# A change to a kernel

A Trainium2 kernel in raw Bass. Each change is traced through the code before it is run; then its result is given, and at the end why.

## The inputs

From the reference program:

~~~python
D_MODEL = 1024
BATCH = 1
SEQ = 256
DEPTH = 2
HEAD_DIM = 128
MOBA_HEADS = 4
RET_HEADS = 4
MOBA_BLOCK = 256
MOBA_TOPK = 3
MOBA_QCHUNK = 32
RET_CHUNK = 128
CONV_WIDTH = 3
PEER_HEADS = 8
PEER_NKEYS = 128
PEER_NEXPERTS = PEER_NKEYS * PEER_NKEYS
PEER_TOPK = 16
PEER_DKEY = 256
PEER_TOKCHUNK = 128
ROPE_THETA = 10000.0
EPS = 1e-6
N_EVEN = (DEPTH + 1) // 2
N_ODD = DEPTH // 2
MOBA_W = MOBA_HEADS * HEAD_DIM
RET_W = RET_HEADS * HEAD_DIM
EVEN_SPLITS = (MOBA_W, MOBA_W, MOBA_W, RET_W, RET_W, RET_W, RET_W)
EVEN_IN = sum(EVEN_SPLITS)
EVEN_OUT_IN = MOBA_W + RET_W
DEPTH_2 = 1
CHUNK = 64
N_PREV_CHUNKS = 8
BAND = (N_PREV_CHUNKS + 1) * CHUNK
HEAD_DIM_2 = 64
N_HEADS_ATTN = 8
N_HEADS_RWKV = 8
D_ATTN = N_HEADS_ATTN * HEAD_DIM_2
D_RWKV = N_HEADS_RWKV * HEAD_DIM_2
REL_CLIP = 128
DECAY_LORA = 64
AAA_LORA = 64
MV_LORA = 32
GATE_LORA = 160
N_GROUPS = 4
EXPERTS_PER_GROUP = 8
N_EXPERTS = N_GROUPS * EXPERTS_PER_GROUP
TOP_K_IN_GROUP = 2
D_EXPERT = 256
D_PLE = 256
def setup_inputs(seed=0):
    out = dict(first_inputs(seed))
    for name, value in second_inputs(seed + 1).items():
        if name != "x":
            out[name + "_2"] = value
    return out
def setup_inputs(seed=0):
    import zlib
    import numpy as np
    out = dict(_drawn_inputs(seed))
    spreads = {}
    factors = {'norm_ffn': 3.673,
     'rel_bias_2': 28.765,
     'decay_up_2': 8.0,
     'aaa_base_2': 8.0,
     'k_k_2': 193.057,
     'k_a_2': 8.0,
     'r_k_2': 3.427,
     'gn_g_2': 32.141,
     'gn_b_2': 92.158,
     'w_branch_attn_2': 2.705,
     'router_grp_bias_2': 21.163,
     'router_exp_bias_2': 22.397}
    for name, (base, spread) in spreads.items():
        noise = np.random.default_rng([zlib.crc32(name.encode()), seed]).standard_normal(out[name].shape)
        drawn = base * np.exp(spread * noise) if base else spread * noise
        out[name] = __import__('jax').numpy.asarray(drawn.astype(out[name].dtype))
    for name, factor in factors.items():
        out[name] = (out[name] * factor).astype(out[name].dtype)
    return out
~~~

## The kernel

This version passes the check below. Parts that the changes do not touch are left out, as marked.

~~~python
from contextlib import ExitStack
import numpy as np
import concourse.bass as bass
from concourse import mybir
ALU = mybir.AluOpType
ACT = mybir.ActivationFunctionType
F32 = mybir.dt.float32
F32R = mybir.dt.float32r
BF16 = mybir.dt.bfloat16
U32 = mybir.dt.uint32
AX = mybir.AxisListType.X
P = 128
T = 256
NX = T // P
D = 1024
KD = D // P
RING = 4
PAIR = 2
BLK = 1024
EPS = 1e-6
LN_EPS = 1e-5
GN_EPS = 64e-5
ALPHA = 2.0 ** 0.25
NEG = -1e30
LAYERS = 2
HEADS1 = 4
HD1 = 128
PEER_H = 8
NK = 128
TOPK = 16
HALF = NK // 2
GTOK = 4
PARTS = 3
HEADS2 = 8
HD2 = 64
RW_TILES = 15
CH = 32
NCH = T // CH
GATE_EARLY = 10
NEXP = 32
DEXP = 256
ATT_COLS = 3 * P
STREAM = [("even_qk", 16), ("even_vg", 12), ("even_out", 8)]
# ... lines 44 to 49 left out
BASE, _n = {}, 0
for _name, _k in STREAM:
    BASE[_name] = _n
    _n += _k
FMBASE, _n = {}, 0
for _name, _k in STREAM:
    if _name in ("even_qk", "odd_in", "qk2", "rw2", "gate2") or _name[:6] in ("peer_q", "peer_u"):
        FMBASE[_name] = _n
        _n += _k
WHOLE = ("peer_keys0", "peer_keys1", "branch", "ple_proj")
SPLIT, SPLIT_BLOCKS = {}, []
# ... lines 61 to 64 left out
SPLIT_PLACE = {g: s for s, g in enumerate(SPLIT_BLOCKS)}
def _order(*names):
    return {name: n + 1 for n, name in enumerate(names)}
NORMED = {name: NX * n for name, n in _order("mix0", "cat", "ffn0", "route0", "mix1", "ffn1", "route1", "blk2", "band", "ln0", "comb", "ln1", "ln2").items()}
FM = _order("mix0", "cat", "ffn0", "mix1", "ffn1", "blk2", "band", "til", "rwkv", "mixed", "ln0", "comb", "comb_rest", "ln1")
ROOT = _order("mix0", "ret", "ffn0", "mix1", "ffn1", "final", "ln_in", "kk", "gn", "ln0", "ln1", "ln2")
# ... lines 71 to 75 left out
NVEC = _n
CA, CB, CC = {}, {}, {}
# ... lines 78 to 93 left out
    def put(tab, arr, name, val):
        s, n = tab[name]
        arr[:, s:s + n] = val
# ... lines 97 to 127 left out
def build(nc, dram, out):
    with ExitStack() as ctx:
        def sb(name, cols, dt=F32):
            return ctx.enter_context(nc.sbuf_tensor(name, [P, cols], dt))
        def ps(name, banks):
            return ctx.enter_context(nc.psum_tensor(name, [P, banks, 512], F32))
        def sem(name):
            return ctx.enter_context(nc.semaphore(name))
        ring = ctx.enter_context(nc.sbuf_tensor("ring", [P, RING, BLK], F32))
        resid = ctx.enter_context(nc.sbuf_tensor("resid", [P, NX, D], F32))
        const_a = sb("const_a", CA["all"][1])
        vec = sb("vec", NVEC)
        gains = ctx.enter_context(nc.sbuf_tensor("gains", [P, 2, D], F32))
        whi = ctx.enter_context(nc.sbuf_tensor("whi", [P, PAIR, BLK], F32R))
        wlo = ctx.enter_context(nc.sbuf_tensor("wlo", [P, PAIR, BLK], F32R))
        xh = ctx.enter_context(nc.sbuf_tensor("xh", [P, KD, T], F32R))
        xl = ctx.enter_context(nc.sbuf_tensor("xl", [P, KD, T], F32R))
        mid_hi = ctx.enter_context(nc.sbuf_tensor("mid_hi", [P, 2 * T], F32R))[:, :]
        mid_lo = ctx.enter_context(nc.sbuf_tensor("mid_lo", [P, 2 * T], F32R))[:, :]
        hid_hi, hid_lo = xh[:, 0:RING, :], xl[:, 0:RING, :]
        aux = sb("aux", 9 * NK * GTOK // 2)
        def aux16(off, n):
            return aux[:, off // 2:(off + n) // 2].bitcast(BF16)
# ... lines 151 to 163 left out
        def at(off, *dims):
            n = int(np.prod(dims))
            assert off + n <= NK * T
            v = arena[:, off:off + n]
            if len(dims) == 2:
                v = v.rearrange("p (a b) -> p a b", b=dims[1])
            elif len(dims) == 3:
                v = v.rearrange("p (a b c) -> p a b c", b=dims[1], c=dims[2])
            return v
        def ca(name):
            return const_a[:, CA[name][0]:CA[name][0] + CA[name][1]]
        def cc(name):
            return const_c[:, CC[name][0]:CC[name][0] + CC[name][1]]
        def vcol(name, i, n=1):
            return vec[:, VEC[name] + i:VEC[name] + i + n]
# ... lines 179 to 181 left out
        def cb(name):
            return const_b[:, CB[name][0]:CB[name][0] + CB[name][1]]
# ... lines 184 to 195 left out
        hid = at(0, NK, T)
# ... lines 197 to 284 left out
        acc = ps("acc", 4)
        prod = ps("prod", 2)
        gen = ps("gen", 2)
        landed = [sem(f"landed{i}") for i in range(RING)]
        hi_ready = sem("hi_ready")
        hi_used = sem("hi_used")
        lo_ready = [sem(f"lo_ready{i}") for i in range(PAIR)]
        w_used = sem("w_used")
        fm_out = sem("fm_out")
        acc_out = sem("acc_out")
        gen_mm = sem("gen_mm")
        gen_out = sem("gen_out")
        x_in = sem("x_in")
        small_in = sem("small_in")
        table_b_in = sem("table_b_in")
# ... lines 300 to 326 left out
        low_act = sem("low_act")
        lora_mm = sem("lora_mm")
        lora_out = sem("lora_out")
        logw_ready = sem("logw_ready")
        exp_ready = sem("exp_ready")
        til_ready = sem("til_ready")
        sq_ready = sem("sq_ready")
        scan_mm = sem("scan_mm")
        state_ready = sem("state_ready")
        branch_out = sem("branch_out")
        silu_ready = sem("silu_ready")
        mid_ready = sem("mid_ready")
        comb_mm = sem("comb_mm")
        max_ready = sem("max_ready")
        moe_exp = sem("moe_exp")
        ple_sig = sem("ple_sig")
        v_chain = sem("v_chain")
        a_chain = sem("a_chain")
        out_done = sem("out_done")
        turned = {}
        block = ctx.enter_context(nc.Block())
        @block.sync
        def _(sp):
            def load(g, src, i=0, n=RING):
                if g >= RING:
                    if g - RING in SPLIT_PLACE:
                        s = SPLIT_PLACE[g - RING]
                        sp.wait_ge(lo_ready[s % PAIR], s // PAIR + 1 + n // PAIR * i)
                    else:
                        sp.wait_ge(w_used, g - RING + 1 + n * i)
                sp.dma_start(ring[:, g % RING, :], src).then_inc(landed[g % RING], 16)
            def stream(name, src, n):
                base = BASE[name]
                for b in range(min(n, RING)):
                    load(base + b, src[b])
                whole = n // RING
                if whole > 2:
                    with sp.Fori(0, whole - 1) as i:
                        for j in range(RING):
                            load(base + RING + j, src[RING * i + RING + j], i)
                else:
                    for b in range(RING, RING * whole):
                        load(base + b, src[b])
                for b in range(max(RING, RING * whole), n):
                    load(base + b, src[b])
            for name in ("even_qk", "even_vg", "even_out"):
                stream(name, dram[name], dict(STREAM)[name])
            for layer in range(LAYERS):
                if layer == 1:
                    stream("odd_in", dram["odd_in"], 24)
                    stream("odd_out", dram["odd_out"], 8)
                stream(f"peer_q{layer}", dram[f"peer_q{layer}"], 16)
                stream(f"peer_keys{layer}", dram[f"peer_keys{layer}"], 2)
                stream(f"peer_u{layer}", dram[f"peer_u{layer}"], NK)
                stream(f"peer_v{layer}", dram["peer_v"][layer].rearrange("(a c) d -> c a d", c=NK), NK)
            stream("qk2", dram["qk2"], 8)
            stream("v2", dram["v2"], 4)
            stream("rw2", dram["rw2"], RW_TILES)
            stream("gate2", dram["gate2"], 16)
            for n, name in enumerate(("branch_a", "branch_r")):
                for j in range(4):
                    load(BASE["branch"] + 4 * n + j, dram[name][j])
            stream("out2", dram["out2"], 8)
            g = BASE["moe"]
            for j in range(4):
                load(g + j, (dram["exp_gate"], dram["exp_up"])[j // 2][j % 2])
            def expert(g, e, i):
                for j in range(4):
                    load(g + j, (dram["exp_gate"], dram["exp_up"])[j // 2][2 * e + j % 2], i, 12)
                for j in range(2):
                    load(g + 4 + j, dram["exp_down"][2 * e - 2 + j], i, 12)
            with sp.Fori(0, (NEXP - 2) // 2) as i:
                for j in range(2):
                    expert(g + 4 + 6 * j, 2 * i + 1 + j, i)
            expert(g + 4 + 6 * (NEXP - 2), NEXP - 1, 0)
            for j in range(2):
                load(g + 6 * NEXP - 2 + j, dram["exp_down"][2 * NEXP - 2 + j])
            stream("ple_proj", dram["ple_proj"], 2)
            stream("ple_gate", dram["ple_gate"], 8)
            for x in range(NX):
                sp.wait_ge(normed, NORMED["ln2"] - NX + x + 1)
                sp.dma_start(out.rearrange("a (x p) d -> p (a x) d", p=P)[:, x, :], resid[:, x, :]).then_inc(out_done, 16)
            sp.wait_ge(out_done, 16 * NX)
        @block.gpsimd
        def _(pool):
            def rest(g, s, i=0):
                pool.wait_ge(hi_ready, s + 1 + RING * i)
                if s >= PAIR:
                    pool.wait_ge(w_used, SPLIT_BLOCKS[s - PAIR] + 1 + RING * i)
                pool.tensor_tensor(wlo[:, s % PAIR, :], ring[:, g % RING, :], whi[:, s % PAIR, :].bitcast(F32), ALU.subtract)\
                    .then_inc(lo_ready[s % PAIR], 1)
            def rests(name, n):
                g, s = BASE[name], SPLIT[name]
                for b in range(RING):
                    rest(g + b, s + b)
                if n >= 3 * RING:
                    with pool.Fori(0, n // RING - 1) as i:
                        for j in range(RING):
                            rest(g + RING + j, s + RING + j, i)
# ... lines 426 to 430 left out
            def gain(row, src, used=None):
                if used:
                    pool.wait_ge(normed, NORMED[used])
                pool.dma_start(gains[:, row, :], src.partition_broadcast(P)).then_inc(gain_in[row], 16)
# ... lines 435 to 441 left out
            rests("peer_q0", 16)
            rests("peer_u0", 2 * NK)
            gain(1, dram["norm_ffn"][1], "ffn0")
            rests("odd_in", 32)
            gain(0, dram["ln_in_g"], "mix1")
            rests("peer_q1", 16)
            gain(1, dram["ln_in_b"], "ffn1")
            rests("peer_u1", 2 * NK)
            pool.wait_ge(w_used, BASE["peer_v1"] + NK)
            pool.dma_start(final_gain, dram["final_norm"].partition_broadcast(P)).then_inc(final_in, 16)
            pool.wait_ge(arena_free, 1)
# ... lines 453 to 458 left out
            def norm_gains(n, used):
                gain(0, dram["ln_g"][n], used)
                gain(1, dram["ln_b"][n], used)
# ... lines 462 to 470 left out
        def _(pe):
            gi = [0]
            au = [0]
            def arrive(g):
                pe.wait_ge(landed[g % RING], 16 * (g // RING + 1))
                return ring[:, g % RING, :]
            def gen_bank():
                if gi[0] >= 2:
                    pe.wait_ge(gen_out, gi[0] - 1)
                gi[0] += 1
                return gen[:, (gi[0] - 1) % 2, :]
            def acc_free():
                if au[0]:
                    pe.wait_ge(acc_out, au[0])
                au[0] += 1
            def rounded(s, i, n):
                pe.wait_ge(hi_ready, s + 1 + n * i)
                return whi[:, s % PAIR, :]
            def rest(s, i, n):
                pe.wait_ge(lo_ready[s % PAIR], s // PAIR + 1 + n // PAIR * i)
                return wlo[:, s % PAIR, :]
            def fm_passes(dst, s, i, n):
                w = rounded(s, i, n)
                for k in range(KD):
                    pe.matmul(dst, w[:, k * P:(k + 1) * P], xh[:, k, :], start=(k == 0), stop=False)
                    mm = pe.matmul(dst, w[:, k * P:(k + 1) * P], xl[:, k, :], start=False, stop=False)
                mm.then_inc(hi_used, 1)
                w = rest(s, i, n)
                for k in range(KD):
                    mm = pe.matmul(dst, w[:, k * P:(k + 1) * P], xh[:, k, :], start=False, stop=(k == KD - 1))
                mm.then_inc(w_used, 1)
            def fm_split(name, b, i=0):
                s, f = SPLIT[name] + b, FMBASE[name] + b
                if f >= 2:
                    pe.wait_ge(fm_out, f - 1 + RING * i)
                fm_passes(prod[:, f % 2, 0:T], s, i, RING)
            def tm_block(name, b, kpair, banks):
                s = SPLIT[name] + b
                def rows(w, part, start, stop):
                    for x in range(NX):
                        for k in range(2):
                            mm = pe.matmul(acc[:, banks[x], :], part[:, 2 * kpair + k, x * P:(x + 1) * P],
                                           w[:, k * 512:(k + 1) * 512], start=(start and k == 0), stop=(stop and k == 1))
                    return mm
                w = rounded(s, 0, RING)
                rows(w, xh, kpair == 0, False)
                rows(w, xl, False, False).then_inc(hi_used, 1)
                rows(rest(s, 0, RING), xh, False, kpair == KD // 2 - 1).then_inc(w_used, 1)
            def tm_square(name):
                acc_free()
                for b in range(8):
                    tm_block(name, b, b % 4, (b // 4, 2 + b // 4))
            def turn(src, tiles, name):
                turned[name] = gi[0]
                for x in range(NX):
                    pe.wait_ge(normed, NORMED[name] - NX + x + 1)
                    for q in range(tiles // 4):
                        bank = gen_bank()
                        for k in range(4):
                            mm = pe.transpose(bank[:, k * P:(k + 1) * P], src[:, x, (4 * q + k) * P:(4 * q + k + 1) * P], ident)
                        mm.then_inc(gen_mm, 1)
            def attend_scores(q_of, k_of):
                acc_free()
                for h in range(4):
                    pe.matmul(acc[:, h, 0:P], q_of(h)[:, 0:P], k_of(h)[:, 0:P], start=True, stop=True)
                    pe.matmul(acc[:, h, P:ATT_COLS], q_of(h)[:, P:T], k_of(h), start=True, stop=True).then_inc(att_s, 1)
            def attend_values(soft, turned, p_sb, pT, v_of, width):
                for h in range(4):
                    pe.wait_ge(att_p, soft + h + 1)
                    bank = gen_bank()
                    for b in range(3):
                        mm = pe.transpose(bank[:, b * P:(b + 1) * P], p_sb[:, h, b * P:(b + 1) * P], ident)
                    mm.then_inc(gen_mm, 1)
                for h in range(4):
                    pe.wait_ge(att_pt, turned + h + 1)
                    values(pT, v_of, h, width, h == 3)
            def values(pT, v_of, h, width, last):
                cols_ = slice(h * width, (h + 1) * width)
                pe.matmul(prod[:, 0, cols_], pT[:, h, 0:P], v_of(0, h), start=True, stop=True)
                pe.matmul(prod[:, 1, cols_], pT[:, h, P:2 * P], v_of(0, h), start=True, stop=False)
                mm = pe.matmul(prod[:, 1, cols_], pT[:, h, 2 * P:3 * P], v_of(1, h), start=False, stop=True)
                if last:
                    mm.then_inc(att_o, 1)
# ... lines 554 to 559 left out
            for b in range(12):
# ... lines 561 to 563 left out
                if b < 8:
                    pe.wait_ge(fm_out, 2 * b + 2)
                    pe.matmul(gen_bank(), cb("rot"), qk1[:, 2 * b:2 * b + 2, :].rearrange("p a b -> p (a b)"),
                              start=True, stop=True).then_inc(gen_mm, 1)
# ... lines 568 to 582 left out
            def peer(layer):
# ... lines 584 to 588 left out
                for b in range(2):
                    pe.wait_ge(fm_out, FMBASE[f"peer_q{layer}"] + 8 * (b + 1))
                    w = arrive(BASE[f"peer_keys{layer}"] + b)
                    for x in range(NX):
# ... lines 593 to 599 left out
                    pe.wait_ge(gen_mm, gi[0])
                    pe.nop().then_inc(w_used, 1)
                vs, hb = SPLIT[f"peer_v{layer}"], layer * NK
                tb = 2 * layer * HALF
                def hidden(i, j):
                    fm_split(f"peer_u{layer}", j, i)
                def token_gates(i, j, half):
                    n = tb + half * HALF + j
                    pe.wait_ge(hot_ready, n + 1 + RING * i)
                    if n >= 2:
                        pe.wait_ge(gated, n - 1 + RING * i)
                    for t in range(GTOK):
                        for g in range(PARTS):
                            mm = pe.matmul(gen[:, j % 2, t * HALF:(t + 1) * HALF], hot1[:, j % 2, :, t], hot2[:, j % 2, g, :, t],
                                           start=(g == 0), stop=(g == PARTS - 1))
                    mm.then_inc(tok_mm, 1)
                def down(i, j, first=False, last=False):
                    def value(d, w, h, start, stop):
                        return pe.matmul(acc[:, d // 2, (d % 2) * T:(d % 2 + 1) * T], w[:, d * P:(d + 1) * P], h[:, j % RING, :],
                                         start=start, stop=stop, skip_group_check=True)
# ... lines 620 to 626 left out
                    for d in range(KD):
                        mm = value(d, w, hid_hi, False, last)
                    mm.then_inc(w_used, 1)
                with pe.Fori(0, HALF // RING - 2) as i:
                    for j in range(RING):
# ... lines 632 to 680 left out
            for b in range(4):
                tm_block("v2", b, b, (0, 1))
            pe.wait_ge(fm_out, FMBASE["rw2"])
            def band(r):
                def rows(h, tile):
                    hh = 4 * r + h
                    return qk2[HD2 * (hh % 2):HD2 * (hh % 2 + 1), tile + hh // 2, :]
                return lambda h: rows(h, 0), lambda h: rows(h, 4), \
                    lambda x, h: v2[:, x, (4 * r + h) * HD2:(4 * r + h + 1) * HD2]
            q_of, k_of, v_of = band(0)
            attend_scores(q_of, k_of)
            for b in range(RW_TILES):
                fm_split("rw2", b)
            pe.wait_ge(fm_out, FMBASE["gate2"])
            attend_values(4, 8, sc2, pT2, v_of, HD2)
            q_of, k_of, v_of = band(1)
# ... lines 697 to 715 left out
            def head_sums(src, count):
                pe.wait_ge(sq_ready, count)
                for q in range(2):
                    pe.matmul(gen_bank(), cc("ones64"), src[:, 2 * q:2 * q + 2, :].rearrange("p a b -> p (a b)"),
                              start=True, stop=True).then_inc(gen_mm, 1)
# ... lines 721 to 731 left out
            def by_head(lhs, rhs, x):
                for q in range(2):
                    bank = gen_bank()
                    rows = slice(64 * q, 64 * q + 64)
                    for pr in range(4):
                        mm = pe.matmul(bank[:, pr * P:(pr + 1) * P], lhs[rows, pr, x * P:(x + 1) * P],
                                       rhs[rows, pr, x * P:(x + 1) * P], start=True, stop=True)
                    mm.then_inc(gen_mm, 1)
            def square(lhs, rhs):
                for q in range(2):
                    bank = gen_bank()
                    for u in range(4):
                        mm = pe.matmul(bank[:, u * P:(u + 1) * P], lhs[:, 4 * q + u, :], rhs[:, 4 * q + u, :],
                                       start=True, stop=True)
                    mm.then_inc(gen_mm, 1)
            def all_out():
                pe.wait_ge(gen_out, gi[0])
# ... lines 749 to 825 left out
            def branch(b, dst, src):
                w = arrive(BASE["branch"] + b)
                for f in range(2):
                    for k in range(4):
                        mm = pe.matmul(dst[:, f * T:(f + 1) * T], w[:, (2 * k + f) * P:(2 * k + f + 1) * P],
                                       src[:, k, :], start=(k == 0), stop=(k == 3))
                mm.then_inc(w_used, 1)
            acc_free()
            for j in range(4):
                branch(j, acc[:, j, :], ya_fm)
            pe.wait_ge(fm_ready, FM["rwkv"])
            pe.wait_ge(fm_out, FMBASE["gate2"] + 16)
            for j in range(4):
                if j >= 2:
# ... lines 840 to 851 left out
            es = SPLIT["moe"]
            def up_products(s, e, i=0, first=False, parts=(0, 1)):
                for n in parts:
                    if not first:
                        pe.wait_ge((silu_ready, mid_ready)[n], e + 2 * i)
                    for f in range(2):
                        fm_passes(prod[:, n, f * T:(f + 1) * T], s + 2 * n + f, i, 12)
            def expert_weights(e, i=0):
                pe.matmul(gen[:, 0, 0:T], cc("ones")[0:NEXP, :], comb_d[0:NEXP, e + 2 * i, :], start=True, stop=True)\
                    .then_inc(comb_mm, 1)
# ... lines 862 to 869 left out
            acc_free()
            def expert_down(s, i=0, first=False, last=False):
                for f in range(2):
                    def rows(w, mid, start, stop):
                        for x in range(NX):
                            for n in range(2):
                                mm = pe.matmul(acc[:, 2 * x + n, :], mid[:, f * T + x * P:f * T + (x + 1) * P],
                                               w[:, n * 512:(n + 1) * 512], start=start, stop=stop, skip_group_check=True)
                        return mm
                    w = rounded(s + f, i, 12)
                    rows(w, mid_hi, first and f == 0, False)
                    rows(w, mid_lo, False, False).then_inc(hi_used, 1)
                    rows(rest(s + f, i, 12), mid_hi, False, last and f == 1).then_inc(w_used, 1)
            expert_weights(0)
            up_products(es + 4, 1, parts=(1,))
            expert_weights(1)
            expert_down(es + 8, first=True)
            pe.wait_ge(fm_ready, FM["comb_rest"])
            with pe.Fori(0, (NEXP - 2) // 2) as i:
                for j in range(2):
                    up_products(es + 10 + 6 * j, 2 + j, i)
                    expert_weights(2 + j, i)
                    expert_down(es + 14 + 6 * j, i)
            pe.wait_ge(mid_ready, NEXP)
            expert_down(es + 6 * NEXP - 2, last=True)
            acc_free()
            pe.wait_ge(ple_in, 16)
            for b in range(2):
                w = arrive(BASE["ple_proj"] + b)
                for x in range(NX):
                    for k in range(2):
                        mm = pe.matmul(acc[:, 2 * x + b, :], pT_ple[:, k, x * P:(x + 1) * P], w[:, k * 512:(k + 1) * 512],
                                       start=(k == 0), stop=(k == 1))
                mm.then_inc(w_used, 1)
            turn(resid, KD, "ln1")
            pe.wait_ge(fm_ready, FM["ln1"])
            tm_square("ple_gate")
        @block.scalar
        def _(act):
            def take(name, b, dst, func, **kw):
                act.wait_ge(w_used, BASE[name] + b + 1)
                act.activation(dst, prod[:, (FMBASE[name] + b) % 2, 0:T], func, **kw).then_inc(fm_out, 1)
            def rounded(name, b, i=0, n=RING):
                g, s = BASE[name] + b, SPLIT[name] + b
                act.wait_ge(landed[g % RING], 16 * (g // RING + 1) + 16 * (n // RING) * i)
                if s >= PAIR:
                    act.wait_ge(hi_used, s - PAIR + 1 + n * i)
                    act.wait_ge(lo_ready[s % PAIR], s // PAIR + n // PAIR * i)
                act.activation(whi[:, s % PAIR, :], ring[:, g % RING, :], ACT.Copy).then_inc(hi_ready, 1)
            def round_x(name):
                for n in range(NX * KD // 4):
                    x, q = n // 2, n % 2
                    act.wait_ge(gen_mm, turned[name] + n + 1)
                    act.activation(xh[:, 4 * q:4 * q + 4, x * P:(x + 1) * P],
                                   gen[:, (turned[name] + n) % 2, :].rearrange("p (a b) -> p a b", b=P), ACT.Copy)\
                        .then_inc(x_rounded, 1)
            def rounded_take(name, n, dst, func, then=None, first=0, last=None):
                for b in range(first, last or n):
                    if b + PAIR < n:
                        rounded(name, b + PAIR)
                    elif then:
                        rounded(then, b + PAIR - n)
                    take(name, b, dst(b), func)
            def round_blocks(name, first, last):
                for b in range(first, last):
                    rounded(name, b)
            def root(name, dst, src):
                act.wait_ge(ms_ready, ROOT[name])
                act.activation(dst, src, ACT.Sqrt).then_inc(root_ready, 1)
            def norm_root(name):
                root(name, st[:, 4:6], st[:, 2:4])
            def soft(base, s):
                for h in range(4):
                    act.wait_ge(att_m, base + h + 1)
                    act.activation(s[:, h, 0:P], s[:, h, 0:P], ACT.Exp, bias=st[:, 16 + h:17 + h],
                                   accum_out=st[:, 24 + h:25 + h])
                    act.activation(s[:, h, P:ATT_COLS], s[:, h, P:ATT_COLS], ACT.Exp, bias=st[:, 20 + h:21 + h],
                                   accum_out=st[:, 28 + h:29 + h]).then_inc(att_p, 1)
            act.dma_start(resid[:, :, :], dram["x"].rearrange("a (x p) d -> p (a x) d", p=P)).then_inc(x_in, 16)
            round_blocks("even_qk", 0, PAIR)
            norm_root("mix0")
            round_x("mix0")
            rounded_take("even_qk", 16, lambda b: qk1[:, b, :], ACT.Copy, "even_vg")
            round_blocks("even_vg", PAIR, 10)
            act.wait_ge(w_used, BASE["even_vg"] + 8)
            for n, dst in enumerate((v_moba, v_ret)):
                for x in range(NX):
                    mv = act.activation(dst[:, x, :], acc[:, 2 * n + x, :], ACT.Copy)
            mv.then_inc(acc_out, 1)
            round_blocks("even_vg", 10, 12)
            round_blocks("even_out", 0, PAIR)
            act.wait_ge(w_used, BASE["even_vg"] + 12)
            for x in range(NX):
                mv = act.activation(g_ret[:, x, :], acc[:, x, :], ACT.Silu)
            mv.then_inc(acc_out, 1)
            soft(0, sc1)
            root("ret", st[:, 56:64], st[:, 48:56])
            round_x("cat")
            round_blocks("even_out", PAIR, 8)
            def peer(layer):
                q, u, v = f"peer_q{layer}", f"peer_u{layer}", f"peer_v{layer}"
                round_blocks(q, 0, PAIR)
                norm_root(f"ffn{layer}")
                round_x(f"ffn{layer}")
                rounded_take(q, 16, lambda b: peer_qT[:, b, :], ACT.Copy, u)
                def hidden(i):
                    for j in range(RING):
                        rounded(u, j + PAIR, i)
                        act.wait_ge(w_used, BASE[u] + j + 1 + RING * i)
                        act.activation(hid[:, RING * i + j, :], prod[:, (FMBASE[u] + j) % 2, 0:T], ACT.Gelu).then_inc(fm_out, 1)
                early = 12
                with act.Fori(0, early) as i:
                    hidden(i)
                act.wait_ge(topk_ready, layer + 1)
                act.activation(sel_i[:, 2, :, :], sel_i[:, 2, :, :], ACT.Exp).then_inc(gate_exp, 1)
                with act.Fori(early, NK // RING) as i:
                    hidden(i)
                def chunk(j, i=0):
                    if j >= PAIR:
                        rounded(v, j, i)
                    if j >= RING:
                        act.wait_ge(w_used, BASE[v] + j - RING + 1 + RING * i)
                    act.activation(hid_hi[:, j % RING, :], hid[:, RING * i + j, :], ACT.Copy).then_inc(hh_ready, 1)
                for half in range(2):
                    act.wait_ge(gated, 2 * layer * HALF + (half + 1) * HALF)
                    if half == 0:
                        for j in range(RING):
                            chunk(j)
                    with act.Fori(half * (HALF // RING - 1), (half + 1) * HALF // RING - 1) as i:
                        for j in range(RING):
                            chunk(RING + j, i)
                act.wait_ge(w_used, BASE[v] + NK)
                for n in range(4):
                    mv = act.activation(peer_yT[:, 2 * n:2 * n + 2, :].rearrange("p a b -> p (a b)"), acc[:, n, :], ACT.Copy)
                mv.then_inc(acc_out, 1)
            peer(0)
            round_blocks("odd_in", 0, PAIR)
            norm_root("mix1")
            round_x("mix1")
            rounded_take("odd_in", 24, lambda b: (cv_b, cv_c, cv_h)[b % 3][:, b // 3, :], ACT.Copy, "odd_out")
            round_blocks("odd_out", PAIR, 8)
            peer(1)
            round_blocks("qk2", 0, PAIR)
            norm_root("final")
            norm_root("ln_in")
            round_x("blk2")
            rounded_take("qk2", 8, lambda b: qk2[:, b, :], ACT.Copy, "v2")
            round_blocks("v2", PAIR, 4)
            round_blocks("rw2", 0, PAIR)
            act.wait_ge(w_used, BASE["v2"] + 4)
            for x in range(NX):
                mv = act.activation(v2[:, x, :], acc[:, x, :], ACT.Copy)
            mv.then_inc(acc_out, 1)
            soft(4, sc2)
            rounded_take("rw2", RW_TILES, lambda b: cols[:, b, 1:T + 1], ACT.Copy)
            round_blocks("gate2", 0, PAIR)
            soft(8, sc2)
            act.wait_ge(shifted, 1)
            act.activation(low[0:64, 0, :], low[0:64, 0, :], ACT.Tanh).then_inc(low_act, 1)
            act.activation(low[:, 1:3, :], low[:, 1:3, :], ACT.Sigmoid).then_inc(low_act, 1)
            for n in range(6):
                act.wait_ge(lora_mm, n + 1)
                for j in range(2):
                    f = 2 * (n % 2) + j
                    src = prod[:, n % 2, j * T:(j + 1) * T]
                    if n < 4:
                        dst, base = ((e2, vcol("decay", f)), (aa_fm, vcol("aaa", f)))[n // 2]
# ... lines 1037 to 1041 left out
            gate = lambda b: gates2[b // 2][:, b % 2, :]
            rounded_take("gate2", 16, gate, ACT.Sigmoid, last=4)
            act.wait_ge(logw_ready, 1)
            act.activation(a_til, a_til, ACT.Exp)
# ... lines 1046 to 1054 left out
            def silu(b, e, i=0):
                act.wait_ge(w_used, BASE["moe"] + b + 2 + 12 * i)
                act.activation(h_sig[:, e % 2, :], prod[:, 0, :], ACT.Silu).then_inc(silu_ready, 1)
            round_blocks("moe", PAIR, 4)
            silu(0, 0)
# ... lines 1060 to 1066 left out
            silu(4, 1)
            with act.Fori(0, (NEXP - 2) // 2) as i:
                for j in range(2):
                    for b in range(8 + 6 * j, 14 + 6 * j):
                        rounded("moe", b, i, 12)
                    silu(10 + 6 * j, j, i)
            round_blocks("moe", 6 * NEXP - 4, 6 * NEXP)
            act.wait_ge(w_used, BASE["ple_proj"] + 2)
            for n in range(4):
                mv = act.activation(ple[:, n // 2, (n % 2) * 512:(n % 2 + 1) * 512], acc[:, n, :], ACT.Copy)
# ... lines 1077 to 1080 left out
            round_blocks("ple_gate", PAIR, 8)
            act.wait_ge(w_used, BASE["ple_gate"] + 8)
            for n in range(4):
                mv = act.activation(sig_ple[:, n // 2, (n % 2) * 512:(n % 2 + 1) * 512], acc[:, n, :], ACT.Sigmoid)
# ... lines 1085 to 1087 left out
        def _(dve):
            chain = [0]
            taken = [0]
            def link(ins):
                chain[0] += 1
                ins.then_inc(v_chain, 1)
                dve.wait_ge(v_chain, chain[0])
            def group():
                dve.wait_ge(gen_mm, taken[0] + 1)
                taken[0] += 1
                return gen[:, (taken[0] - 1) % 2, :]
            def wide(ap, axis, n):
                shape = list(ap.shape)
                shape.insert(axis, n)
                return ap.unsqueeze(axis).broadcast_to(shape)
            def rstd(name):
                dve.wait_ge(root_ready, ROOT[name])
                link(dve.reciprocal(st[:, 6:8], st[:, 4:6]))
            def mean_square(eps):
                for x in range(NX):
                    link(dve.tensor_tensor_reduce(ln_sq, resid[:, x, :], resid[:, x, :], 1.0, 0.0, ALU.mult, ALU.add,
                                                  st[:, x:x + 1]))
                dve.tensor_scalar(st[:, 2:4], st[:, 0:2], 1.0 / D, eps, ALU.mult, ALU.add).then_inc(ms_ready, 1)
            def rms_norm(name):
                mean_square(EPS)
                rstd(name)
                row = ("mix0", "ffn0", "mix1", "ffn1").index(name)
                dve.wait_ge(gain_in[row % 2], 16 * (row // 2 + 1))
                for x in range(NX):
                    dve.scalar_tensor_tensor(xn[:, x, :], resid[:, x, :], st[:, 6 + x:7 + x], gains[:, row % 2, :],
                                             ALU.mult, ALU.mult).then_inc(normed, 1)
# ... lines 1119 to 1139 left out
            def take_fm(dst, tiles):
                for x in range(NX):
                    for q in range(tiles // 4):
                        bank = group().rearrange("p (a b) -> p a b", b=P)
                        link2(dve.tensor_copy(dst[:, 4 * q:4 * q + 4, x * P:(x + 1) * P], bank))
                dve.sem_inc(fm_ready, 1)
            def take_split(whole=None):
                for x in range(NX):
                    for q in range(KD // 4):
                        bank = group().rearrange("p (a b) -> p a b", b=P)
                        hi, lo = (t[:, 4 * q:4 * q + 4, x * P:(x + 1) * P] for t in (xh, xl))
                        roundings[0] += 1
                        dve.wait_ge(x_rounded, roundings[0])
                        if whole is not None:
                            dve.tensor_copy(whole[:, 4 * q:4 * q + 4, x * P:(x + 1) * P], bank)
                        link2(dve.tensor_tensor(lo, bank, hi.bitcast(F32), ALU.subtract))
                dve.sem_inc(fm_ready, 1)
            def split_x(src, hi, lo):
                link(dve.tensor_copy(hi, src))
                link(dve.tensor_tensor(lo, src, hi.bitcast(F32), ALU.subtract))
            def link2(ins):
                ins.then_inc(gen_out, 1)
                dve.wait_ge(gen_out, taken[0])
            def add_acc(scale):
                for x in range(NX):
                    c = dve.scalar_tensor_tensor(resid[:, x, :], resid[:, x, :], scale,
                                                 acc[:, 2 * x:2 * x + 2, :].rearrange("p a b -> p (a b)"), ALU.mult, ALU.add)
                c.then_inc(acc_out, 1)
                dve.wait_ge(acc_out, acc_uses[0])
            acc_uses = [0]
            roundings = [0]
            dve.wait_ge(small_in, 32)
            dve.wait_ge(x_in, 16)
            rms_norm("mix0")
            dve.tensor_copy(places, wide(iota, 2, GTOK))
            take_split()
            dve.wait_ge(table_b_in, 16)
            for n in range(8):
                dve.wait_ge(fm_out, 2 * n + 2)
                pair = qk1[:, 2 * n:2 * n + 2, :]
                bank = group().rearrange("p (a b) -> p a b", b=T)
# ... lines 1181 to 1184 left out
            def soft(scores, s, scale, bias_of, mask_band):
                for h in range(4):
                    dve.wait_ge(att_s, scores + h + 1)
                    link(dve.scalar_tensor_tensor(s[:, h, :], acc[:, h, 0:ATT_COLS], scale, bias_of(h), ALU.mult, ALU.add))
                    if h == 3:
                        dve.sem_inc(acc_out, 1)
                    if mask_band:
                        dve.memset(s[0:64, h, 64:P], NEG)
                        link(dve.memset(s[0:64, h, 2 * P + 64:3 * P], NEG))
                    dve.tensor_reduce(st[:, 32 + h:33 + h], s[:, h, 0:P], AX, ALU.max)
                    link(dve.tensor_reduce(st[:, 36 + h:37 + h], s[:, h, P:ATT_COLS], AX, ALU.max))
                    dve.tensor_scalar(st[:, 16 + h:24:4], st[:, 32 + h:40:4], -1.0, None, ALU.mult).then_inc(att_m, 1)
            def probs_T(pT):
                for h in range(4):
                    bank = group()
                    link2(dve.tensor_copy(pT[:, h, :], bank[:, 0:ATT_COLS]))
                    dve.sem_inc(att_pt, 1)
            def take_heads(n, soft_count, dst, width):
                dve.wait_ge(att_p, soft_count)
                link(dve.reciprocal(st[:, 32:40], st[:, 24:32]))
                dve.wait_ge(att_o, n)
                for x in range(NX):
                    c = dve.tensor_tensor(dst(x).rearrange("p (a b) -> p a b", b=width),
                                          prod[:, x, 0:4 * width].rearrange("p (a b) -> p a b", b=width),
                                          wide(st[:, 32 + 4 * x:36 + 4 * x], 2, width), ALU.mult)
                c.then_inc(att_done, 1)
# ... lines 1211 to 1240 left out
            take_split()
            dve.wait_ge(w_used, BASE["even_out"] + 8)
            acc_uses[0] = 5
            add_acc(1.0)
            def top16(vals, idx, src, n):
                for r in range(2):
                    lo = slice(8 * r, 8 * r + 8)
                    for m in range(n):
                        c = dve.max(vals(m)[:, lo], src(m))
                    link(c)
                    for m in range(n):
                        c = dve.max_index(idx(m)[:, lo], vals(m)[:, lo], src(m))
                    if r == 0:
                        for m in range(n):
                            c = dve.match_replace(src(m), vals(m)[:, lo], src(m), -3.0e38)
                    link(c)
# ... lines 1257 to 1272 left out
            def peer(layer):
# ... lines 1274 to 1280 left out
                for x in range(NX):
                    last = route(x)
                last.then_inc(topk_ready, 1)
                dve.wait_ge(gate_exp, layer + 1)
                gate = sel_i[:, 2, :, :].rearrange("p x (h k) -> p (x h) k", k=TOPK)
# ... lines 1286 to 1297 left out
                def chunk_rest(n, i):
                    dve.wait_ge(hh_ready, layer * NK + n + 1 + RING * i)
                    dve.tensor_tensor(hid_lo[:, n % RING, :], hid[:, n + RING * i, :], hid_hi[:, n % RING, :].bitcast(F32),
                                      ALU.subtract).then_inc(hl_ready, 1)
                for half in range(2):
                    before, chained = (2 * layer + half) * HALF, chain[0]
                    def one_hots(n, i=0):
                        tok = bass.ds(GTOK * n + GTOK * RING * i, GTOK)
                        if before + n:
                            dve.wait_ge(hot_ready, before + n + RING * i)
                        dve.tensor_tensor(hot, places[:, half * HALF:(half + 1) * HALF, :], wide(hk[:, 1, tok], 1, HALF),
                                          ALU.is_equal).then_inc(v_chain, 1)
                        dve.tensor_tensor(hot1[:, n % 2, :, :], places, wide(hk[:, 0, tok], 1, NK), ALU.is_equal)
                        dve.wait_ge(v_chain, chained + n + 1 + RING * i)
                        dve.tensor_tensor(hot2[:, n % 2, :, :, :], wide(hot, 1, PARTS), wide(hk[:, 2:2 + PARTS, tok], 2, HALF),
                                          ALU.mult).then_inc(hot_ready, 1)
                    def gate_group(n, i=0):
                        dve.wait_ge(tok_mm, before + n + 1 + RING * i)
                        h = hid[:, half * HALF:(half + 1) * HALF, bass.ds(GTOK * n + GTOK * RING * i, GTOK)]
                        dve.tensor_tensor(h, h, gen[:, n % 2, 0:GTOK * HALF].rearrange("p (t c) -> p c t", c=HALF), ALU.mult)\
                            .then_inc(gated, 1)
                    one_hots(0)
                    dve.wait_ge(fm_out, FMBASE[f"peer_u{layer}"] + (half + 1) * HALF)
                    with dve.Fori(0, HALF // RING - 1) as i:
                        for j in range(RING):
# ... lines 1323 to 1345 left out
            for k in range(KD):
                dve.wait_ge(fm_out, FMBASE["odd_in"] + 3 * k + 3)
                link(dve.tensor_tensor(cv_u[:, k, 2:T + 2], cv_c[:, k, :], cv_h[:, k, :], ALU.mult))
                link(dve.tensor_scalar(cv_y[:, k, :], cv_u[:, k, 0:T], vcol("conv", k), None, ALU.mult))
# ... lines 1350 to 1352 left out
                link(dve.tensor_tensor(cv_z[:, k, :], cv_b[:, k, :], cv_y[:, k, :], ALU.mult))
            dve.wait_ge(w_used, BASE["odd_out"])
            for k in range(0, KD, 2):
                split_x(cv_z[:, k:k + 2, :], xh[:, k:k + 2, :], xl[:, k:k + 2, :])
                dve.sem_inc(conv_out, 1)
            dve.wait_ge(w_used, BASE["odd_out"] + 8)
            acc_uses[0] = 7
            add_acc(1.0)
# ... lines 1361 to 1374 left out
            for n in range(0, RW_TILES, 3):
                dve.wait_ge(fm_out, FMBASE["rw2"] + n + 3)
                v = rkv[:, n:n + 3, :] if n < 12 else low
                link(dve.tensor_tensor(v, cols[:, n:n + 3, 0:T], cols[:, n:n + 3, 1:T + 1], ALU.subtract))
# ... lines 1379 to 1436 left out
            def masked(dst, mask, also=None):
                for q in range(2):
                    bank = group().rearrange("p (a b) -> p a b", b=P)
                    if also is not None:
                        dve.tensor_tensor(also[0][:, q::2, :], bank, wide(cc(also[1]), 1, 4), ALU.mult)
                    link2(dve.tensor_tensor(dst[:, q::2, :], bank, wide(cc(mask), 1, 4), ALU.mult))
            def stored(dst, plus=None):
                for q in range(2):
                    bank = group().rearrange("p (a b) -> p a b", b=P)
                    d = dst[:, 4 * q:4 * q + 4, :]
                    if plus is None:
                        link2(dve.tensor_copy(d, bank))
                    else:
                        link2(dve.tensor_tensor(d, plus[:, 4 * q:4 * q + 4, :], bank, ALU.add))
# ... lines 1451 to 1520 left out
            for j in range(4):
                dve.wait_ge(w_used, BASE["branch"] + j + 1)
                c = dve.tensor_tensor(mixT[:, 2 * j:2 * j + 2, :], gates2[j],
                                      acc[:, j, :].rearrange("p (a b) -> p a b", b=T), ALU.mult)
            c.then_inc(acc_out, 1)
            dve.wait_ge(acc_out, 12)
            for j in range(4):
                h = slice(2 * j, 2 * j + 2)
                dve.wait_ge(w_used, BASE["branch"] + 4 + j + 1)
                dve.tensor_tensor(mix_tmp, gates2[4 + j], prod[:, j % 2, :].rearrange("p (a b) -> p a b", b=T), ALU.mult)\
                    .then_inc(branch_out, 1)
# ... lines 1532 to 1534 left out
            dve.sem_inc(fm_ready, 1)
            dve.wait_ge(w_used, BASE["out2"] + 8)
            acc_uses[0] = 13
            add_acc(ALPHA)
# ... lines 1539 to 1586 left out
            link2(dve.tensor_copy(combT[0:NEXP, :], bank[0:NEXP, 0:T]))
            def own_rows(first, last):
                dve.tensor_tensor(comb_d[0:NEXP, first:last, :], wide(combT[0:NEXP, :], 1, last - first),
                                  wide(ident[0:NEXP, first:last], 2, T), ALU.mult).then_inc(fm_ready, 1)
            own_rows(0, 2)
            eb = BASE["moe"]
            def weigh(e, i, chained):
# ... lines 1594 to 1596 left out
                dve.wait_ge(silu_ready, e + 1 + 2 * i)
                dve.wait_ge(w_used, first + 4 + 12 * i)
                dve.tensor_tensor(mid, h_sig[:, e % 2, :], prod[:, 1, :], ALU.mult).then_inc(v_chain, 1)
                dve.wait_ge(v_chain, c + 1)
                dve.wait_ge(comb_mm, e + 1 + 2 * i)
                m2 = mid.rearrange("p (a b) -> p a b", b=T)
                dve.tensor_tensor(m2, m2, wide(gen[:, 0, 0:T], 1, 2), ALU.mult).then_inc(v_chain, 1)
                if e:
                    dve.wait_ge(w_used, first + 6 + 12 * i)
                dve.wait_ge(v_chain, c + 2)
                dve.tensor_copy(mid_hi, mid).then_inc(v_chain, 1)
# ... lines 1608 to 1616 left out
            chain[0] += 3 * NEXP
            dve.wait_ge(w_used, eb + 6 * NEXP)
            acc_uses[0] = 14
            add_acc(ALPHA)
# ... lines 1621 to 1627 left out
def _fm(w):
    n = w.shape[1] // P
    return w.reshape(KD, P, n, P).transpose(2, 1, 0, 3).reshape(n, P, BLK)
def _tm(w):
    k, n = w.shape[0] // (2 * P), w.shape[1] // 512
    return w.reshape(k, 2, P, n, 512).transpose(3, 0, 2, 1, 4).reshape(n * k, P, BLK)
def _col(v, tiles):
    return v.reshape(tiles, P).T
# ... lines 1636 to 1683 left out
def kernel(**inputs):
    from concourse.bacc import Bacc
    from concourse.bass_utils import run_bass_kernel_spmd
    arrays = _layout({k: np.asarray(v) for k, v in inputs.items()})
    nc = Bacc("TRN2", target_bir_lowering=False, num_devices=1)
    dram = {k: nc.dram_tensor(f"in_{k}", v.shape, mybir.dt.from_np(v.dtype), kind="ExternalInput").ap()
            for k, v in arrays.items()}
    out = nc.dram_tensor("out_x", (1, T, D), F32, kind="ExternalOutput").ap()
    build(nc, dram, out)
    r = run_bass_kernel_spmd(nc, [{f"in_{k}": v for k, v in arrays.items()}], core_ids=[0])
    return r.results[0]["out_x"]
~~~

## The check

Each version is built for the chip and then run in the instruction-level simulator with its race detector on. The run must end, and the outputs must be finite and agree with the reference within bounds. A version can fail by a data race, a semaphore race, a deadlock, NaN or inf, wrong values, a read of memory that it has not written, or a refusal by the build. The simulator fills memory that was never written with NaN and refuses most reads of bytes that still belong to an earlier tile.

## Change 1, to the kernel above

~~~diff
--- before.py
+++ after.py
@@ -369,6 +369,7 @@
                         load(base + b, src[b])
                 for b in range(max(RING, RING * whole), n):
                     load(base + b, src[b])
+            sp.dma_start(resid[:, :, :], dram["x"].rearrange("a (x p) d -> p (a x) d", p=P)).then_inc(x_in, 16)
             for name in ("even_qk", "even_vg", "even_out"):
                 stream(name, dram[name], dict(STREAM)[name])
             for layer in range(LAYERS):
@@ -945,7 +946,6 @@
                                    accum_out=st[:, 24 + h:25 + h])
                     act.activation(s[:, h, P:ATT_COLS], s[:, h, P:ATT_COLS], ACT.Exp, bias=st[:, 20 + h:21 + h],
                                    accum_out=st[:, 28 + h:29 + h]).then_inc(att_p, 1)
-            act.dma_start(resid[:, :, :], dram["x"].rearrange("a (x p) d -> p (a x) d", p=P)).then_inc(x_in, 16)
             round_blocks("even_qk", 0, PAIR)
             norm_root("mix0")
             round_x("mix0")
@@ -972,11 +972,12 @@
                 norm_root(f"ffn{layer}")
                 round_x(f"ffn{layer}")
                 rounded_take(q, 16, lambda b: peer_qT[:, b, :], ACT.Copy, u)
+                rounded(u, PAIR)
                 def hidden(i):
                     for j in range(RING):
-                        rounded(u, j + PAIR, i)
                         act.wait_ge(w_used, BASE[u] + j + 1 + RING * i)
                         act.activation(hid[:, RING * i + j, :], prod[:, (FMBASE[u] + j) % 2, 0:T], ACT.Gelu).then_inc(fm_out, 1)
+                        rounded(u, j + PAIR + 1, i)
                 early = 12
                 with act.Fori(0, early) as i:
                     hidden(i)
@@ -985,7 +986,7 @@
                 with act.Fori(early, NK // RING) as i:
                     hidden(i)
                 def chunk(j, i=0):
-                    if j >= PAIR:
+                    if j > PAIR:
                         rounded(v, j, i)
                     if j >= RING:
                         act.wait_ge(w_used, BASE[v] + j - RING + 1 + RING * i)
~~~

### Trace

1. The diff, hunk by hunk.
 - Hunk 1 adds an x load on `sp` ahead of the streams: DRAM `x` to `resid`, `x_in` +16.
 - Hunk 2 removes the same DMA from `act`.
 - Hunk 3, in `peer`, adds `rounded(u, PAIR)` before the loops and moves the rounding in `hidden` after the Gelu, with index `j + PAIR + 1`. It touches `whi`, `landed`, `hi_used`, `lo_ready` and `hi_ready`.
 - Hunk 4 makes `chunk` round only for `j > PAIR`.

2. Hunks 1 and 2. Does anyone touch `resid` before the load lands? The first reader is `mean_square`, behind `dve.wait_ge(x_in, 16)`. The count is still 16 from one DMA. The source and destination patterns are unchanged, and the Trainium skill's DMA page lists plain loads for both SP and ACT as HWDGE. The first `load` calls have g < RING and wait on nothing, so SP is not held up. This closes at `dve.wait_ge(x_in, 16)`.

3. Is each block rounded exactly once?
 - Before: `rounded_take(q, ..., u)` rounds u0 and u1. The 32 trips of `hidden` round u2..u129, where u128 and u129 are v0 and v1. Then `chunk` 2, 3 and onward round v2, v3 and so on.
 - After: u2 is rounded ahead of the loops. Trip i=0 rounds u3..u6, trip 15 rounds u63..u66, and trip 31 rounds u127..u130, which are u127, v0, v1 and v2.
 - `chunk(3)` then rounds v3, and `chunk(RING + j, i)` rounds v4 up to v127.
 - Every block is covered once. The split numbering runs on from u to v, as `rests("peer_u0", 2 * NK)` assumes.

4. Is the early `rounded(u, 2)` able to run? It waits for `hi_used` of u0 and `lo_ready` of u0. Both u0 and u1 are already rounded and the q results are taken. PE reaches u0 after the keys without needing more from ACT in the printed lines. This was also the first action of the old loop at j=0, so its position has not changed.

5. Middle of the u loop, block 64. ACT waits `w_used` for u64, runs the Gelu (`fm_out` +1), then rounds u67.
 - Rounding u67 needs `hi_used` for u65 (`s - PAIR + 1`) and the rest of u65.
 - PE at u65 waits `fm_out` for u63, already given, and `hi_ready` for u65, already given.
 - Pool's rest of u65 needs `w_used` of u63.
 - All of these are available without ACT moving on. The overwrite of `whi` slot s%2 is protected by the `hi_used` and `lo_ready` waits. No race and no stall here.

6. Last trip, i=31. Does the same argument hold once the blocks belong to v?
 - j=0: Gelu u124, rounds u127; needs `hi_used` of u125. Fine.
 - j=1: Gelu u125, rounds v0; needs `hi_used` of u126. PE needs `fm_out` of u124. Fine.
 - j=2: Gelu u126, rounds v1; needs `hi_used` of u127. PE needs `fm_out` of u125. Fine.
 - j=3: Gelu u127, rounds v2. With s = SPLIT[v]+2, `act.wait_ge(hi_used, s - PAIR + 1 + n * i)` asks for SPLIT[v]+1 in effect, which is the `hi_used` of v0.

7. Who gives v0's `hi_used`? It comes from the first `down` on PE, whose middle lines are left out. The printed `value` multiplies by `h[:, j % RING, :]` with h among `hid_hi` and `hid_lo`. The high pass over v0 therefore needs `hid_hi` slot 0. That slot is written only by `chunk(0)` on ACT, which increments `hh_ready`; `hid_lo` follows from DVE behind `dve.wait_ge(hh_ready, ...)`. `chunk(0)` stands after the whole `hidden` loop and after `act.wait_ge(gated, ...)`. ACT runs in program order, so it cannot reach `chunk(0)` while it waits at v2.

8. Could another increment fill `hi_used`? Each split block gives one, in stream order; up to u127 the total is SPLIT[v], one short. The whole blocks (`peer_keys`) do not increment it. DVE can finish the first half's gating, since all of `fm_out` for u is given, but gating does not raise `hi_used`. The cycle is: ACT waits for v0's high pass, PE waits for `chunk(0)`'s data, and `chunk(0)` is behind ACT's wait.

9. Why the earlier version escaped: v2 was rounded inside `chunk(2)`, after `chunk(0)` and `chunk(1)` had supplied PE. In hunk 4 `chunk(3)` needs v1's `hi_used` after chunks 0 to 2, which would be fine if reached.

10. Weighing. The x load and the steady u loop hold. The v2 rounding at the last trip of `peer(0)` waits for work that depends on later ACT instructions, on every schedule. No earlier race or wrong value was found. One reliance on omitted lines is that `down` waits for the `hid_hi` data it multiplies, which `hh_ready` and `hl_ready` exist to signal. The forecast is a deadlock in layer 0's PEER stage.

Verdict before the run: it deadlocks (chance of passing: 3 in 100).

### Result

The version deadlocked.

~~~text
DeadlockException: Deadlock detected!
simulate(): machine quiescent with 5 timeline(s) still parked — deadlock:
  Core 0: PE waits for DVE, DVE waits for ACT, ACT waits for PE.
  The program has branches, so an instruction said to be still to come may never run.
  Core 0: PE is stuck at I-3305 (EventSemaphore, just before kernel.py:619): hl_ready (Sem139) is 0 and must be >= 1. DVE I-12227 (TensorTensor, kernel.py:1301) would add 1, but comes 1 instruction after I-14586, where DVE is stuck; 23 more instructions would add to it.
  Core 0: DVE is stuck at I-14586 (FusedRegOps, just before kernel.py:1301): hh_ready (Sem138) is 0 and must be >= 1. ACT I-9988 (Activation, kernel.py:993) would add 1, but comes 4 instructions after I-9982, where ACT is stuck; 23 more instructions would add to it.
  Core 0: ACT is stuck at I-9982 (RegisterAlu, just before kernel.py:919): hi_used (Sem105) is 180 and must be >= 181. PE I-3321 (Matmult, kernel.py:619) would add 1, but comes 16 instructions after I-3305, where PE is stuck; 178 more instructions would add to it.
  Core 0: SP is stuck at I-14434 (FusedRegOps, just before kernel.py:357): lo_ready0 (Sem106) is 91 and must be >= 92. PL I-1036 (TensorTensor, kernel.py:417) adds 1 on each pass of its loop, and PL is stuck in that loop at I-1045; 31 more instructions would add to it.
  Core 0: PL is stuck at I-1045 (EventSemaphore, just before kernel.py:417): hi_ready (Sem104) is 182 and must be >= 183. ACT I-9930 (Activation, kernel.py:919) adds 1 on each pass of its loop, and ACT is stuck in that loop at I-9982; 163 more instructions would add to it.
~~~

## Trying a fix

Steps 7 and 8 found this: ACT's `hi_used` stands at 180 and needs 181, PE lacks `hl_ready` 1, and DVE lacks `hh_ready` 1. The repair must keep v2's rounding behind `chunk(0)`; only the final look-ahead moves back to `chunk(2)`, in both layers.

~~~diff
--- before.py
+++ after.py
@@ -974,9 +974,10 @@
                 rounded_take(q, 16, lambda b: peer_qT[:, b, :], ACT.Copy, u)
                 rounded(u, PAIR)
-                def hidden(i):
+                def hidden(i, ahead=RING):
                     for j in range(RING):
                         act.wait_ge(w_used, BASE[u] + j + 1 + RING * i)
                         act.activation(hid[:, RING * i + j, :], prod[:, (FMBASE[u] + j) % 2, 0:T], ACT.Gelu).then_inc(fm_out, 1)
-                        rounded(u, j + PAIR + 1, i)
+                        if j < ahead:
+                            rounded(u, j + PAIR + 1, i)
                 early = 12
                 with act.Fori(0, early) as i:
@@ -984,8 +985,9 @@
                 act.wait_ge(topk_ready, layer + 1)
                 act.activation(sel_i[:, 2, :, :], sel_i[:, 2, :, :], ACT.Exp).then_inc(gate_exp, 1)
-                with act.Fori(early, NK // RING) as i:
+                with act.Fori(early, NK // RING - 1) as i:
                     hidden(i)
+                hidden(NK // RING - 1, RING - 1)
                 def chunk(j, i=0):
-                    if j > PAIR:
+                    if j >= PAIR:
                         rounded(v, j, i)
                     if j >= RING:
~~~

The last trip rounds u127, v0 and v1, none of which needs v's `hi_used`. ACT then reaches `chunk(0)`, and `chunk(2)` rounds v2 exactly once, as in the passing version. The peeled trip uses a plain integer where a loop value stood, with the same counts. The failing run already passed the u loop of layer 0. A fault hidden in layer 1 remains a small risk, since both layers share this code. Chance of passing: 94 in 100.

The patched version passed the check.

The run confirms the rounding order of the patched version in both layers; it was not run on a chip. The patch cures the fault and gives up one look-ahead per layer, v2's. Hunks 1 and 2, the moved x load, stay and were not tested alone. One phrase of the forecast is off: in "The failing run already passed the u loop of layer 0", ACT was still in that loop, at the last rounding of its last trip.

## Why change 1 failed

The deciding rule, from the code and the message: a wait must not precede, on its own engine, the instruction that its increment depends on. Before the change, `if j >= PAIR` in `chunk` kept v2's rounding behind `chunk(0)` and `chunk(1)`. A chip would hang too (not run); the Trainium skill's hang guide names unsatisfiable semaphore waits as a cause.

The trace in hindsight. Steps 6 to 8 decided it, and the cycle they found holds. The block ranges in step 3 recount correctly. One phrase in step 7 is too wide: `hid_hi` slot 0 is not "written only by `chunk(0)`", since `chunk(4)` and later chunks write it, and `round_x` writes the same bytes of `xh`. The value that v0 needs still comes from `chunk(0)` alone, so the cycle stands. Step 7 rested on left-out lines for the waits in `down`; the message settles that doubt, with PE parked on `hl_ready` and DVE on `hh_ready`. Step 8's remark that DVE can finish the first half's gating rests partly on left-out lines and is not needed for the cycle. Step 2's view of the moved x load fits the patched version, which keeps that load and passes.

To carry over. When a prefetch is moved one block earlier in a loop that runs on into the next stream, work out the last trip's wait value and check that the increment it needs does not depend on an instruction placed later on the same engine.
